# A change to a kernel

A Trainium2 kernel in raw Bass. Each change is traced through the code before it is run; then its result is given, and at the end why.

## The inputs

From the reference program:

~~~python
D_MODEL = 1024
BATCH = 1
SEQ = 256
DEPTH = 1
DEC_BATCH = 8
DEC_SEQ = 4
PAST_LEN = 1024
PAGE_SIZE = 128
MLA_HEADS = 8
MLA_NOPE = 64
MLA_ROPE = 32
MLA_V = 64
Q_LORA = 384
KV_LORA = 256
MLA_SCALE = (MLA_NOPE + MLA_ROPE) ** -0.5
DSA_HEADS = 8
DSA_KV_HEADS = 2
DSA_HEAD_DIM = 64
DSA_SCALE = DSA_HEAD_DIM ** -0.5
IDX_HEADS = 8
IDX_DIM = 64
IDX_ROPE = 32
IDX_TOPK_MAX = 256
IDX_W_SCALE = (IDX_HEADS * IDX_DIM) ** -0.5
REL_BUCKETS = 32
REL_MAX_DIST = 128
PEER_HEADS = 8
PEER_NKEYS = 128
PEER_EXPERTS = PEER_NKEYS * PEER_NKEYS
PEER_QDIM = 256
PEER_HALF = PEER_QDIM // 2
PEER_TOPK = 16
PEER_CHUNK = 256
ROPE_THETA = 10000.0
NORM_EPS = 1e-6
Q_BLOCK = 128
SPLITS = (Q_LORA, KV_LORA, MLA_ROPE, DSA_HEADS * DSA_HEAD_DIM, DSA_KV_HEADS * DSA_HEAD_DIM,
          DSA_KV_HEADS * DSA_HEAD_DIM, IDX_HEADS * IDX_DIM, IDX_DIM, IDX_HEADS)
D_IN = sum(SPLITS)
MIX_WIDTH = MLA_HEADS * MLA_V + DSA_HEADS * DSA_HEAD_DIM
kernel_name = 'hybrid_mla_dsa_peer_step'
~~~

The reference program's inputs, by name, type and shape:

~~~text
x_prompt: float32 [1, 256, 1024]
x_sample: float32 [8, 4, 1024]
cache_ckv: float32 [1, 80, 128, 256]
cache_krope: float32 [1, 80, 128, 32]
cache_k: float32 [1, 80, 128, 2, 64]
cache_v: float32 [1, 80, 128, 2, 64]
cache_kidx: float32 [1, 80, 128, 64]
page_table: int32 [8, 8]
rel_bias: float32 [32, 8]
g_attn: float32 [1, 1024]
w_in: float32 [1, 1024, 2024]
g_q: float32 [1, 384]
w_uq: float32 [1, 384, 768]
g_kv: float32 [1, 256]
w_uk: float32 [1, 256, 8, 64]
w_uv: float32 [1, 256, 8, 64]
w_out: float32 [1, 1024, 1024]
g_ffn: float32 [1, 1024]
w_pq: float32 [1, 1024, 2048]
peer_keys: float32 [1, 8, 2, 128, 128]
peer_u: float32 [1, 16384, 1024]
peer_v: float32 [1, 16384, 1024]
g_final: float32 [1024]
~~~

## The kernel

This version passes the check below. Parts that the changes do not touch are left out, as marked.

~~~python
import math
from contextlib import ExitStack
import numpy as np
import concourse.bass as bass
from concourse import mybir
F32 = mybir.dt.float32
U32 = mybir.dt.uint32
I32 = mybir.dt.int32
ALU = mybir.AluOpType
ACT = mybir.ActivationFunctionType
AX = mybir.AxisListType
DM, SEQ, NB, NT, PAST, PAGE = 1024, 256, 8, 4, 1024, 128
NPG = PAST // PAGE
NH, NOPE, ROPE, VD = 8, 64, 32, 64
QL, KVL = 384, 256
KG, HD = 2, 64
HR = NH // KG
IDX = 64
QKD = IDX + ROPE
# ... lines 20 to 24 left out
REL_B = 32
KEYS, EXPERTS, PTOP = 128, 128 * 128, 16
P = [128, 128, NB * NT]
ROW0 = [0, 128, 256]
SPL = [QL, KVL, ROPE, NH * HD, KG * HD, KG * HD, NH * IDX, IDX, NH]
OFF = [sum(SPL[:i]) for i in range(len(SPL))]
O_CQ, O_CKV, O_KR, O_QB, O_KB, O_VB, O_QI, O_KI, O_WI = OFF
DIN = sum(SPL)
# ... lines 33 to 36 left out
TAKEN = -3e38
GU = 1156
# ... lines 39 to 45 stand in the diff
CW = 256
RU, RV, RD = 7, 9, 4
PAIR = 2
WIDE = 128 // PAIR
RC = 8 * PAIR
GELU_LAG, SUM_LAG, V_LAG = 3, 6, 5
# ... lines 52 to 54 left out
CHOOSE, EARLY = 2, 44
PRELOADED = 4
SLOTS = [128, 128, 32]
BASE = [sum(SLOTS[:t]) for t in range(3)]
FRONT = 5 * W_IN + 4 * W_HEADS + 8 * W_PQ + 16 * CHOOSE
# ... lines 60 to 65 stand in the diff
for n in range(sum(SLOTS)):
    places = [*range(RU), *(RU + i for i, (a, b) in enumerate(U_GUESTS) if a <= n <= b)]
    last = {p: max([m for m in range(n) if U_PLACE[m] == p], default=-1) for p in places}
    U_PLACE.append(min(places, key=lambda p: (last[p], p)))
# ... lines 70 to 81 left out
    V_PLACE[n], V_USE[n] = V_LAST[n] % RV, V_LAST[n] // RV + 1
STAIR = 16 + 15 * 8
# ... lines 84 to 89 stand in the diff
        def sb(name, shape, dt=F32):
            return ctx.enter_context(nc.sbuf_tensor(name, shape, dt))
        def sem(name):
            return ctx.enter_context(nc.semaphore(name))
        ident = sb("ident", [128, 128])
        ropet = sb("ropet", [128, 3, 64])
        wide_c = sb("wide_consts", [128, WIDE_C])
        tri, sel32, sel64 = wide_c[:, 0:256], wide_c[:, 256:288], wide_c[:, 288:288 + WIDE]
        iota16 = wide_c[:, 352:368]
        newmask, rowsum = (wide_c[:, at:at + GRP * 32].rearrange("p (g c) -> p g c", g=GRP) for at in (368, 432))
        first_u = sb("first_u", [128, DM])
        g_turned = sb("g_attn_turned", [128, 8])
# ... lines 102 to 108 stand in the diff
        rep_fan, eps = wide_c[0:64, 496:752], wide_c[:, 752:753]
        rep = rep_fan[0:32, :].rearrange("p (b c) -> p b c", b=NB)
        w_uq = sb("w_uq_sb", [128, 3, NH * QKD])
        uk_t = sb("uk_t", [128, HR, KVL])
# ... lines 113 to 120 left out
        eid = [sb(f"eid{t}", [128, SLOTS[t]], U32) for t in range(3)]
        gate = [sb(f"gate{t}", [128, SLOTS[t]]) for t in range(3)]
        ckv_nat = sb("ckv_nat", [128, 3, KVL])
# ... lines 124 to 127 left out
        small = sb("small", [128, 128 + NB * NPG])
# ... lines 129 to 145 left out
        mix_f = sb("mix_t", [128, 1024])
        xn2 = mix_f
        mix_t = [mix_f[:, 0:8 * P[t]].rearrange("p (k n) -> p k n", k=8) for t in range(3)]
        ql_f = sb("ql_t", [128, 2048])
# ... lines 150 to 153 left out
        cq_t = qn_t[:, 0:3, :]
        qp_t = [qb_t, qn_t]
        shared = sb("shared", [128, SHARED])
# ... lines 157 to 175 left out
        cqn = region("cqn", 128, QL)
# ... lines 177 to 211 left out
        sc = region("sc", 128, 4, KEYS)
        sv = region("sv", 128, 16, PTOP)
        si = region("si", 128, 16, PTOP)
        si_u = region("si_u", 128, 16, PTOP).bitcast(U32)
        cv = region("cv", 128, NH, PTOP)
        ci = region("ci", 128, NH, PTOP).bitcast(U32)
        ca = region("ca", 128, NH, PTOP).bitcast(U32)
        ea = region("ea", 128, NH * PTOP)
        eb = region("eb", 128, NH * PTOP)
        eu = region("eu", 128, NH * PTOP).bitcast(U32)
        gt = region("gt", 128, NH, PTOP)
        placed = si.bitcast(U32)
        pa, pb = ca, carve(shared, 2176, 128, NH, PTOP).bitcast(U32)
# ... lines 225 to 230 stand in the diff
        upper_keys = keys_t[:, 8:16, :].rearrange("p a b -> p (a b)")
        OUT_0 = [xr_odd[:, :], upper_keys, guest[:, 0:1024], guest[:, 1024:2048]]
# ... lines 233 to 235 left out
        zs = [z, z, bias_df[0:32, 0:DIN]]
        loose = [first_u[:, :], more_u[:, :], more_v[:, :], g_fin[:, :]]
        z2_kept = [f[:, :, :].rearrange("p a b -> p (a b)") for f in spread]
        junk = [z[:, 0:DM], shared[:, 0:DM], shared[0:32, 2 * DM:3 * DM]]
# ... lines 240 to 247 stand in the diff
        xr = [xr_even[:, :], xr_odd[:, :]]
        banks = [ctx.enter_context(nc.psum_tensor(f"bank{i}", [128, 512], F32)) for i in range(NRING)]
        bank_full = [sem(f"bank{i}_full") for i in range(NRING)]
        bank_free = [sem(f"bank{i}_free") for i in range(NRING)]
        turn = {}
        def take(pe, name):
            n = turn[name] = len(turn)
            if n >= NRING:
                pe.wait_ge(bank_free[n % NRING], n // NRING)
            return banks[n % NRING]
        def full(ins, name):
            ins.then_inc(bank_full[turn[name] % NRING], 1)
        def ready(eng, name):
            n = turn[name]
            eng.wait_ge(bank_full[n % NRING], n // NRING + 1)
            return banks[n % NRING]
        def drained(ins, name):
            ins.then_inc(bank_free[turn[name] % NRING], 1)
        def read_done(eng, name):
            n = turn[name]
            eng.wait_ge(bank_free[n % NRING], n // NRING + 1)
        class Signal:
            def __init__(self, name, steps, unit=1):
                self.sem, self.unit, self.sent = sem(name), unit, 0
                self.at = {k: i + 1 for i, k in enumerate(steps)}
            def send(self, ins, step):
                self.sent += 1
                assert self.at[step] == self.sent, (self.at, step)
                ins.then_inc(self.sem, self.unit)
# ... lines 277 to 290 stand in the diff
        small_w_in = sem("small_w_in")
        x_in = [sem(f"x{t}_in") for t in tiles]
        y_out = sem("y_stored")
        w_in_slot = [sem(f"w_slot{i}_in") for i in range(4)]
# ... lines 295 to 298 left out
        page_ids_in = sem("page_ids_in")
        idx_in = [sem(f"index_pages{b}_in") for b in range(2)]
        lat_in = [sem(f"latent_pages{i}_in") for i in range(3)]
        kv_in = [sem(f"kv_pages{i}_in") for i in range(4)]
        scr_d_out, scr_s_out, bias_in = sem("scratch_d_out"), sem("scratch_s_out"), sem("bias_in")
        bias_row_out = sem("bias_row_stored")
        stored_z = sem("stored_z")
        x_root_ready = Signal("x_root_ready", tiles)
        cq_ready = Signal("cq_ready", tiles)
# ... lines 308 to 318 left out
        queries_ready = sem("sample_queries_ready")
# ... lines 320 to 328 left out
        first_pair_scored = sem("first_two_heads_of_a_quad_scored")
        gate_sub = sem("gate_sub")
        gate_exp = sem("gate_exp")
        slots_ready = sem("slots_ready")
        chain_v, chain_a = sem("vector_chain"), sem("scalar_chain")
        links = {"v": 0, "a": 0}
        def link(eng, ins):
            k, s = {id(nc.vector): ("v", chain_v), id(nc.scalar): ("a", chain_a)}[id(eng)]
            links[k] += 1
            ins.then_inc(s, 1)
            eng.wait_ge(s, links[k])
        def place(n):
# ... lines 341 to 350 left out
        def lodged(eng, w, c):
            i = [k for k in range(4) if (w, c) in LODGED[k]][0]
            eng.wait_ge(lodge_in[i], 16 * (LODGED[i].index((w, c)) + 1))
            return lodge_view(lodge[i], w, c)
        u_in = [sem(f"u{i}_in") for i in range(RU + 2)]
        v_in = [sem(f"v{i}_in") for i in range(RV + len(V_END))]
        dots_done = sem("dots_done")
        spread_done, sums_done = sem("spread_weights_of_quads_done"), sem("sums_of_quads_done")
        bias_s_in = sem("sample_bias_in")
# ... lines 360 to 362 left out
        class Experts:
# ... lines 364 to 371 left out
            def advance(self, w):
                self.weight += w
                self.log.append((self.t, w))
                assert self.weight <= SHARES[self.t], (self.t, self.weight)
                first, end = FIRST_SLOT[self.t:self.t + 2]
                until = first + (end - first) * self.weight // SHARES[self.t] - self.lag
                while self.n < until:
                    self.slot(max(self.t - 1, 0), self.n)
                    self.n += 1
            def closer(self, lag):
                first, end = FIRST_SLOT[self.t:self.t + 2]
# ... lines 383 to 388 left out
        T = nc.tensor
        V = nc.vector
        A = nc.scalar
        def mm(o, l, r, start=True, stop=True):
            return T.matmul(o, lhsT=l, rhs=r, start=start, stop=stop, skip_group_check=True)
        def tr(o, i):
# ... lines 395 to 414 stand in the diff
                full(i, ("z", c, t))
            def next_tiles_z(c, first, end):
# ... lines 417 to 458 left out
            experts = Experts("PE", sum_slot, SUM_LAG)
# ... lines 460 to 785 left out
            def first_wo_product(c, first, end):
                b = banks[turn["wo", c, 0] % NRING] if first else take(pe, ("wo", c, 0))
                if c == 0:
                    pe.wait_ge(out_0_in, 16 * 4)
# ... lines 790 to 811 left out
            def first_query_product():
                pe.wait_ge(first_pq_in, 32)
                pe.wait_ge(keys_in, 16)
# ... lines 815 to 831 left out
            def query_product(c, t):
                n = P[t]
                b = take(pe, ("pq", c, t))
                for half in range(2 if t == 2 else 0):
                    w = chunk_wait((t, "pq", 2 * c + half))
# ... lines 837 to 841 left out
                for q in range(4 if t < 2 else 0):
                    if (c, t) == (1, 0):
                        pe.wait_ge(pq_1_in, 16 * 4)
                        w = [quarter(PQ_1, q // 2, k) for k in range(8)]
                    else:
                        w = lodged(pe, "pq", c)[:, q // 2, :, :] if t == 0 else chunk_wait((t, "pq", 2 * c + q // 2))
                        w = [w[:, k, :] for k in range(8)]
                    j = q % 2
                    for k in range(8):
                        i = mm(b[:, q * n:(q + 1) * n], w[k][:, j * 128:(j + 1) * 128], xt[t][:, k, 0:n], k == 0, k == 7)
# ... lines 852 to 857 stand in the diff
                read_done(pe, ("pq", c, t))
                if t == 2:
# ... lines 860 to 875 left out
                if (c, t) == (2, 0):
                    pe.wait_ge(keys_in, 32)
                b = take(pe, ("sc", c, t))
# ... lines 879 to 888 stand in the diff
                    cq_turn(0)
                z_product(0, c)
# ... lines 891 to 896 stand in the diff
            for t in tiles:
                experts.front(t)
                heads_part(t)
                if t < 2:
                    if t == 0:
                        pe.wait_ge(consts_in, CONSTS_IN)
# ... lines 903 to 922 left out
                for c in range(4):
# ... lines 924 to 929 left out
                        query_product(c, t)
# ... lines 931 to 937 stand in the diff
            experts.rest(2)
# ... lines 939 to 944 left out
        def _(act):
            def copy(name, o, i, last=True, scale=1.0):
# ... lines 947 to 957 stand in the diff
                z1_kept_done.send(A.activation(o, acc[:, 512 * (c % 2):512 * (c % 2) + ZC[c]], ACT.Copy, scale=x_root[1]), c)
# ... lines 959 to 979 left out
            experts = Experts("Activation", gelu_slot, GELU_LAG)
            share = experts.share
            def root(step, cols=slice(4, 5)):
                s = small[0:P[step[1]], cols]
                square_ready.wait(act, step)
                root_ready.send(A.activation(s, s, ACT.Sqrt), step)
            def y_root(t):
# ... lines 987 to 990 left out
                act.wait_ge(sums_done, (BASE[t] + SLOTS[t]) // PAIR)
# ... lines 992 to 1002 left out
            def split(a, m, n):
                return a.rearrange("p (a b) -> p a b", a=m)[:, :, 0:n]
# ... lines 1005 to 1009 left out
            def index_relus(t):
                for g in range(HG[t]):
# ... lines 1012 to 1014 left out
                    drained(A.activation(relu[g % 2][:, :], b[:, :], ACT.Relu), ("idx", t, g))
                    share(1)
# ... lines 1017 to 1023 stand in the diff
                    cq_evac(t)
# ... lines 1025 to 1128 left out
            def sample():
# ... lines 1130 to 1160 left out
                def folded(kind, g):
                    k = ready(act, (kind + "fold", g))
                    for c in range(2):
# ... lines 1164 to 1167 left out
                        else:
                            half = slice(c * 64, c * 64 + 64)
# ... lines 1170 to 1198 left out
            def gate_exps(t, p):
                h, m = PARTS[t][p]
                g = gt[:, h:h + m, :]
                act.wait_ge(gate_sub, CHOSEN[t] + p + 1)
# ... lines 1203 to 1218 left out
            for t in tiles:
                root(("x", t), slice(5 + t, 6 + t))
# ... lines 1221 to 1227 stand in the diff
                b = ready(act, ("z", c, 0))
                copy(("z", c, 0), z[:, c * 512:c * 512 + ZC[c]], b[:, 0:ZC[c]], scale=x_root[0])
# ... lines 1230 to 1234 left out
            for t in tiles:
# ... lines 1236 to 1247 left out
                if t == 0:
                    act.wait_ge(consts_in, CONSTS_IN)
# ... lines 1250 to 1299 left out
        def _(dve):
            def dot_slot(t, n):
# ... lines 1302 to 1304 left out
                V.tensor_tensor_reduce(out=u, in0=u, in1=xr[j], scale=1.0, scalar=0.0,
                                       op0=ALU.mult, op1=ALU.add, accum_out=dots[:, k:k + 1]).then_inc(dots_done, 1)
# ... lines 1307 to 1314 left out
            experts = Experts("DVE", dot_slot, 0)
# ... lines 1316 to 1322 left out
            def norm(src, gain, o, col):
                a = small[0:src.shape[0], col:col + 1]
                return V.scalar_tensor_tensor(out=o, in0=src, scalar=a, in1=gain, op0=ALU.mult, op1=ALU.mult)
            def rms(src, gain, o, step, sig, t):
                square_ready.send(mean_square(src, DM, 4, o), step)
                root_ready.wait(dve, step)
# ... lines 1329 to 1332 left out
            def rope(t, src, heads, stride, o, o_stride):
# ... lines 1334 to 1355 left out
            def copies(t):
                n, zt = P[t], zs[t]
# ... lines 1358 to 1362 left out
            def norms(t):
                n, zt = P[t], zs[t]
                z_q, z_kv = zt[0:n, O_CQ:O_CQ + QL], zt[0:n, O_CKV:O_CKV + KVL]
                mean_square(z_q, QL, 0, cqn[0:n, :])
# ... lines 1367 to 1374 stand in the diff
                if t == 0:
# ... lines 1376 to 1378 left out
                else:
# ... lines 1380 to 1385 stand in the diff
                post_ready.send(copies(t) if t else i, t)
                link(V, rope(t, zt[0:n, O_QI:O_QI + 1], NH, IDX, qq[0:n, 0, 0:1], QKD))
# ... lines 1388 to 1410 left out
            def prompt(t):
# ... lines 1412 to 1414 left out
                first = mask
                for g in range(HG[t]):
                    read_done(dve, ("idx", t, g))
                    for j in range(hp):
# ... lines 1419 to 1421 left out
                        first = iscore[:, 0:nk]
# ... lines 1423 to 1428 left out
                def best(r):
                    src = iwork[:, 0:nk] if r else iscore[:, 0:nk]
                    link(V, V.max(small[:, 24:32], src))
                    link(V, V.match_replace(out=iwork[:, 0:nk], in_to_replace=small[:, 24:32], in_values=src,
                                            imm_value=TAKEN))
# ... lines 1434 to 1437 left out
                def add_mask(g):
# ... lines 1439 to 1442 left out
                    hs = slice(4 * g, 4 * g + 4)
                    link(V, V.tensor_tensor(bias_and_mask[:, hs, :], bias_d[:, hs, 128:256], free(iscore, (0, 4), (1, 128)), ALU.add))
                steps = [(k, g) for k in "md" for g in range(HG[t])]
                def logits(n, kind, g):
# ... lines 1447 to 1451 left out
                    if kind == "m":
                        add = free(mask, (0, hp), (1, nk))
# ... lines 1454 to 1516 left out
                    drained(V.tensor_scalar(relu_s[g], k[:, :], 0.0, wcol[:, g:g + 1], ALU.max, ALU.mult), ("is", b, g))
# ... lines 1518 to 1600 left out
            def top16(score, work, values, index, last=None):
# ... lines 1602 to 1608 left out
                if last:
                    drained(i, last)
# ... lines 1611 to 1619 left out
            def best_keys(t, h0, m, name):
                n, b = 128, ready(dve, name)
                top16([b[0:n, j * 128:(j + 1) * 128] for j in range(2 * m)], [sc[0:n, j, :] for j in range(2 * m)],
                      [sv[0:n, 2 * h0 + j, :] for j in range(2 * m)], [si_u[0:n, 2 * h0 + j, :] for j in range(2 * m)], name)
            def choose(t, p, pause):
                n, (h0, m) = 128, PARTS[t][p]
                hs = slice(h0, h0 + m)
                ks = slice(16 * h0, 16 * (h0 + m))
                pause()
                V.tensor_tensor(cand[:, 0:m, 0:16], free(sv[:, 2 * h0, 0:1], (32, m), (0, 16)),
                                free(sv[:, 2 * h0 + 1, 0:1], (32, m), (1, 16)), ALU.add)
                link(V, V.tensor_tensor(cand[:, 0:m, 16:STAIR].rearrange("p h (a b) -> p h a b", b=8),
                                        free(sv[:, 2 * h0, 1:2], (32, m), (1, 15), (0, 8)),
                                        free(sv[:, 2 * h0 + 1, 0:1], (32, m), (0, 15), (1, 8)), ALU.add))
                c_ = [cand[0:n, h, :] for h in range(m)]
                top16(c_, c_, [cv[0:n, h0 + h, :] for h in range(m)], [ci[0:n, h0 + h, :] for h in range(m)])
                pause()
                V.tensor_tensor(gt[0:n, hs, :], cv[0:n, hs, :], free(cv[0:n, h0, 0:1], (PTOP, m), (0, PTOP)),
                                ALU.subtract).then_inc(gate_sub, 1)
                for half, step in enumerate((1024.0, 128.0)):
                    V.scalar_tensor_tensor(out=free(placed[:, 2 * h0 + half, 0:1], (32, m), (1, 16)), in0=free(iota16[:, 0:1], (0, m), (1, 16)),
                                           scalar=step, in1=free(si_u[:, 2 * h0 + half, 0:1], (32, m), (1, 16)), op0=ALU.mult, op1=ALU.add)
                link(V, V.tensor_scalar(pa[:, hs, :], ci[:, hs, :], 0x1F8, 7, ALU.bitwise_and, ALU.logical_shift_left))
                V.scalar_tensor_tensor(out=pb[:, hs, :], in0=pa[:, hs, :], scalar=2048.0, in1=pa[:, hs, :],
                                       op0=ALU.is_ge, op1=ALU.mult)
                link(V, V.tensor_scalar(pa[:, hs, :], pa[:, hs, :], 1024.0, 0.0, ALU.subtract, ALU.max))
                link(V, V.scalar_tensor_tensor(out=pb[:, hs, :], in0=ci[:, hs, :], scalar=128.0, in1=pb[:, hs, :],
                                               op0=ALU.mult, op1=ALU.subtract))
                for half, (place, e) in enumerate(((pa, ea), (pb, eb))):
                    link(V, V.tensor_tensor(free(hot[:, 0, 0:1], (256, m), (16, PTOP), (1, 16)),
                                            free(place[:, h0, 0:1], (16, m), (1, PTOP), (0, 16)),
                                            free(placed[:, 2 * h0 + half, 0:1], (32, m), (0, PTOP), (1, 16)), ALU.bitwise_xor))
                    link(V, V.tensor_reduce(out=e[:, ks], in_=hot[:, 0:16 * m, :], axis=AX.X, op=ALU.min))
                    if half == 0:
                        pause()
                for j, q in SPREAD[t]:
# ... lines 1656 to 1661 stand in the diff
                gates = gt[:, :, :].rearrange("p h k -> p (h k)")
                for j, q in SPREAD[t]:
                    i = V.tensor_tensor(by_head(laid(t, p, j, q, gate[t]), m), by_head(picked(t, p, j, q, gates), m),
# ... lines 1665 to 1671 stand in the diff
            def picked(t, p, j, q, a):
                (h0, m), w, every = PARTS[t][p], PART[t], 128 // PART[t]
# ... lines 1674 to 1677 left out
            def x_turned(t):
                for c in range(2):
# ... lines 1680 to 1686 stand in the diff
                square_ready.send(mean_square(x_in_sb[t][0:n, :], DM, 5 + t, junk[t]), ("x", t))
                if t == 0:
# ... lines 1689 to 1691 left out
                if t == 2:
                    link(V, i)
                    for q in range(1, 4):
# ... lines 1695 to 1706 stand in the diff
                post(t)
                if t < 2:
                    if t == 0:
                        dve.wait_ge(consts_in, CONSTS_IN)
# ... lines 1711 to 1715 left out
                for c in (0, 1) if t else (1, 0):
# ... lines 1717 to 1722 left out
                    drained(i, ("wo", c, t))
# ... lines 1724 to 1726 left out
                if t == 0:
                    b = ready(dve, ("x2", 0, 0))
                    drained(V.tensor_tensor(xt[0][:, 0:4, :], b[:, :].rearrange("p (a b) -> p a b", a=4),
# ... lines 1730 to 1732 left out
                for c in range(4):
# ... lines 1734 to 1743 left out
                    elif c:
                        for i in range(2 if c == 1 else 0):
                            experts.advance(CHOOSE)
                        best_keys(t, 2 * c, 2, ("sc", c, t))
# ... lines 1748 to 1756 stand in the diff
                if t:
                    experts.rest(t - 1)
# ... lines 1759 to 1764 left out
            assert handovers["PE"] == handovers["Activation"] == handovers["DVE"]
            for t in (1, 2):
# ... lines 1767 to 1777 stand in the diff
                                ).then_inc(bias_in, 16)
            def fetch_v(n):
# ... lines 1780 to 1784 left out
                if n == END_X:
                    pool.wait_ge(sums_done, BASE[2] // PAIR + 1)
                elif n in V_END:
                    pool.wait_ge(dots_done, max(m for m in range(N_SLOTS) if U_PLACE[m] == V_END[n]) + 1)
                elif n >= RV:
                    pool.wait_ge(sums_done, V_LAST[n] // PAIR + 1)
# ... lines 1791 to 1793 left out
                ).then_inc(v_in[V_PLACE[n]], 16)
            for t in tiles:
# ... lines 1796 to 1802 stand in the diff
                        pool.wait_ge(sums_done, 1)
                    if n == U_GUESTS[1][0]:
                        pool.wait_ge(sums_done, BASE[1] // PAIR + 1)
                    if U_LAST[n] >= 0:
                        pool.wait_ge(dots_done, U_LAST[n] + 1)
                    nc.gpsimd.indirect_dma_start(
                        out=u_ring[U_PLACE[n]], out_offset=None, in_=inp["peer_u"],
                        in_offset=bass.IndirectOffsetOnAxis(ap=eid[t][:, j:j + 1], axis=0)).then_inc(u_in[U_PLACE[n]], 16)
# ... lines 1811 to 1815 left out
        def _(sp):
            def load(o, i, s):
                sp.dma_start(o, i).then_inc(s, 16)
# ... lines 1819 to 1836 stand in the diff
                else:
                    load(lodge[i].rearrange("p (h c) -> p h c", h=2),
# ... lines 1839 to 1858 left out
            def store_rows(t):
                n, zt = P[t], zs[t]
# ... lines 1861 to 1891 left out
            def output(t):
                y_ready.wait(sp, t)
                if t < 2:
# ... lines 1895 to 1910 stand in the diff
                load(o, i, consts_in)
# ... lines 1912 to 1954 left out
            sp.dma_start(zs[2], scr_z2).then_inc(z_in, 16)
# ... lines 1956 to 1966 left out
            for h in range(NH):
                sp.dma_start(bias_s[h * NT:(h + 1) * NT, 0:PAST + NT],
                             bass.AP(scr_s.tensor, h * NT * WS + NT - 1, [[WS - 1, NT], [1, PAST + NT]])).then_inc(bias_s_in, 16)
# ... lines 1970 to 1998 left out
def shape_constants():
    f = np.float32
    pos = np.concatenate([np.arange(SEQ), np.tile(PAST + np.arange(NT), NB)]).astype(f)
# ... lines 2002 to 2011 stand in the diff
    ht = np.arange(32) % NT
# ... lines 2013 to 2022 left out
    rope = np.zeros((3 * 128, 64), f)
    rope[0:288] = np.concatenate([cos, cos, -sin, sin], 1)
    tri = np.where(col <= np.arange(128)[:, None], 0, NEG)
    c = {
        "ident": np.eye(128),
        "rope": rope.reshape(3, 128, 64).transpose(1, 0, 2),
        "wide": np.concatenate([tri, sel, np.tile(np.arange(16), (128, 1)), newmask.reshape(128, -1), rowsum.reshape(128, -1),
# ... lines 2030 to 2036 stand in the diff
    a = {k: np.asarray(v) for k, v in inputs.items()}
    def columns(w):
        return w.reshape(8, 128, -1, CW).transpose(2, 1, 0, 3).reshape(-1, 128, 8 * CW)
    w_in = a["w_in"][0].reshape(8, 128, DIN)
    a["w_in"] = np.concatenate([w_in[:, :, 512 * c:512 * c + n].transpose(1, 0, 2).reshape(128, -1) for c, n in enumerate(ZC)], 1)
    half = NH * VD
    mixed = a["w_out"][0, half:].reshape(KG, HR, HD, DM).transpose(1, 0, 2, 3).reshape(half, DM)
    a["g_attn"] = a["g_attn"][0].reshape(8, 128).T
    a["g_ffn_turned"] = a["g_ffn"][0].reshape(8, 128).T
# ... lines 2046 to 2051 stand in the diff
    a["peer_keys"] = a["peer_keys"][0].transpose(3, 0, 1, 2).reshape(128, 2 * NH, KEYS)
    pool = a["cache_k"].shape[1]
# ... lines 2054 to 2068 left out
def kernel(**inputs):
# ... lines 2070 to 2072 left out
    arrays, inp, cst, out = {}, {}, {}, {}
    laid = laid_out(inputs)
    for name in INPUTS:
        a = np.ascontiguousarray(laid[name])
        arrays[f"in_{name}"] = a
        inp[name] = nc.dram_tensor(f"in_{name}", a.shape, mybir.dt.from_np(a.dtype), kind="ExternalInput").ap()
    inp["peer_u"], inp["peer_v"] = (inp[n].rearrange("l e d -> (l e) d") for n in ("peer_u", "peer_v"))
    for name, a in shape_constants().items():
        arrays[f"const_{name}"] = a
        cst[name] = nc.dram_tensor(f"const_{name}", a.shape, F32, kind="ExternalInput").ap()
    for name, shape in OUTPUTS.items():
        out[name] = nc.dram_tensor(f"out_{name}", shape, F32, kind="ExternalOutput").ap()
    scr_b = nc.dram_tensor("bias_rows", (NH, GU), F32, kind="Internal").ap()
# ... lines 2086 to 2091 left out
~~~

## The check

Each version is built for the chip and then run in the instruction-level simulator with its race detector on. The run must end, and the outputs must be finite and agree with the reference within bounds. A version can fail by a data race, a semaphore race, a deadlock, NaN or inf, wrong values, a read of memory that it has not written, or a refusal by the build. The simulator fills memory that was never written with NaN and refuses most reads of bytes that still belong to an earlier tile.

## Change 1, to the kernel above

~~~diff
--- before.py
+++ after.py
@@ -39,7 +39,7 @@
 WIDE_C, SHORT_C = 753, 33
 WD = 383
 WS = 1031
-FIRST_IN, HOT_IN, NORM_IN, POST_IN, CONSTS_IN = 16 * 2, 16 * 2, 16 * 3, 16 * 2, 16 * 5
+POST_IN, CONSTS_IN = 16 * 3, 16 * 5
 NRING = 4
 SHARED = 4800
 NW = 2
@@ -60,6 +60,8 @@
 SHARES = [18 * CHOOSE, FRONT + 12 + 9 * W_PROMPT, FRONT - 8 * CHOOSE + 3 * W_INDEX + 2 * STEPS * sum(W_MID.values())]
 PARTS = [[(0, 1), (1, 1), (2, 2), (4, 2), (6, 2)], [(2 * c, 2) for c in range(4)], [(0, 1), (1, 1)]]
 STARTS = [[16 * h for h, _ in p] for p in PARTS]
+STARTS[0].insert(1, 8)
+GIVEN = [sum(len(p) for p in STARTS[:t]) for t in range(3)]
 CHOSEN = [sum(len(p) for p in PARTS[:t]) for t in range(3)]
 U_GUESTS = [(24, 118), (144, sum(SLOTS) - 1)]
 U_PLACE, U_LAST, U_USE = [], [], []
@@ -84,6 +86,18 @@
 FIRST_SLOT = [0, EARLY, 128, 256]
 def free(ap, *dims):
     return bass.AP(ap.tensor, ap.offset, [list(ap.ap[0])] + [list(d) for d in dims])
+def bucket_runs():
+    dist = np.maximum(PAST + NT - 1 - np.arange(GU), 0)
+    nf = np.maximum(dist, 1).astype(np.float32)
+    large = 16 + (np.log(nf / np.float32(16)) / np.float32(math.log(8.0)) * np.float32(16)).astype(np.int32)
+    bucket = np.where(dist < 16, dist, np.minimum(large, REL_B - 1))
+    runs = []
+    for j, b in enumerate(bucket.tolist()):
+        if runs and runs[-1][0] == b:
+            runs[-1][2] += 1
+        else:
+            runs.append([b, j, 1])
+    return runs
 def build(nc, inp, cst, out, scr_b, scr_d, scr_s, scr_z2):
     ctx = ExitStack()
     with ctx:
@@ -102,7 +116,7 @@
         g_ffn_turned = sb("g_ffn_turned", [128, 8])
         g_ffn = sb("g_ffn_sb", [128, DM])
         g_fin = sb("g_fin_sb", [128, DM])
-        g_q = sb("g_q_sb", [128, QL])
+        g_q = sb("g_q_sb", [128, 3])
         g_kv = sb("g_kv_sb", [128, KVL])
         short_c = sb("short_consts", [32, SHORT_C])
         newmask_i, ones = short_c[:, 0:32], short_c[:, 32:33]
@@ -225,6 +239,7 @@
         q_pre = [shared[:, 2304 + 128 * i:2432 + 128 * i] for i in range(2)]
         cand = ql_f[:, 0:2 * STAIR].rearrange("p (h c) -> p h c", h=2)
         hot = ql_f[:, 512:1024].rearrange("p (s c) -> p s c", c=16).bitcast(U32)
+        first_cand, first_hot = shared[:, 2304:2304 + STAIR], shared[:, 2440:2696].bitcast(U32)
         lodge = [rows_f[:, 0:4096], rows_f[:, 4096:8192], rows_f[:, 8192:12288], wflat[:, :]]
         LODGED = [[("in", 0)], [("in", 1)], [("in", 2)], [("in", 3), ("pq", 2), ("pq", 3)]]
         guest = shared[:, SHARED - 2048:SHARED]
@@ -240,8 +255,7 @@
         x_root = [small[0:128, 5 + t:6 + t] for t in range(3)]
         x_in_sb = [x[0], x[1], shared[0:32, DM:2 * DM]]
         xt_in = [xt[0], rows_f[:, 12288:13312].rearrange("p (k n) -> p k n", k=8), xt_2[:, :].rearrange("p (k n) -> p k n", k=8)]
-        hot_u = ql_f[0:32, 0:GU]
-        relb = small[0:32, 120:128]
+        rel_t = mix_f[0:NH, 0:REL_B]
         bias_row = bias_df[0:NH, 0:GU]
         acc = ctx.enter_context(nc.psum_tensor("acc", [128, DM], F32))
         xr_even = ctx.enter_context(nc.psum_tensor("xr_even", [128, DM], F32))
@@ -277,14 +291,15 @@
             def wait(self, eng, step):
                 eng.wait_ge(self.sem, self.at[step] * self.unit)
         tiles = [0, 1, 2]
-        first_in = sem("first_consts_in")
-        w_in_half = sem("first_half_of_w_in_0_in")
+        ident_in, first_in, rel_in = sem("ident_in"), sem("g_attn_in"), sem("rel_bias_in")
+        w_in_quarter, w_in_half = sem("first_quarter_of_w_in_0_in"), sem("second_quarter_of_w_in_0_in")
+        w_uq_in, bias_row_ready = sem("w_uq_in"), sem("bias_row_ready")
         consts_in = sem("consts_in")
         z1_done = Signal("z_columns_of_tile_1_multiplied", range(4))
         z1_kept_done = Signal("z_columns_of_tile_1_evacuated", range(4))
-        hot_in, post_in, keys_in = sem("hot_in"), sem("post_consts_in"), sem("keys_in")
+        post_in, keys_in = sem("post_consts_in"), sem("keys_in")
         lodge_in = [sem(f"lodge{i}_in") for i in range(4)]
-        norm_in, out_0_in, pq_1_in = sem("norm_consts_in"), sem("first_half_of_w_out_in"), sem("second_block_of_w_pq_in")
+        g_q_in, out_0_in, pq_1_in = sem("g_q_in"), sem("first_half_of_w_out_in"), sem("second_block_of_w_pq_in")
         first_pq_in = sem("first_pq_in")
         loose_in, g_fin_in = sem("second_half_of_w_out_in"), sem("g_fin_in")
         z2_out, z_in = sem("z2_stored"), sem("z_loaded")
@@ -395,20 +410,16 @@
             return T.transpose(o, i, ident[0:i.shape[0], 0:i.shape[0]])
         @block.tensor
         def _(pe):
-            def bias_rows():
-                pe.wait_ge(hot_in, HOT_IN)
-                for c in range(3):
-                    w = min(512, GU - 512 * c)
-                    b = take(pe, ("bias", c))
-                    full(mm(b[0:NH, 0:w], relb, hot_u[:, c * 512:c * 512 + w]), ("bias", c))
             def z_product(t, c):
                 if c == 0:
-                    pe.wait_ge(w_in_half, 16)
+                    pe.wait_ge(w_in_quarter, 16)
                     w = lodge_view(lodge[0], "in", 0)
                 else:
                     w = lodged(pe, "in", c)
                 b = take(pe, ("z", c, t))
                 for k in range(8):
+                    if (c, k) == (0, 2):
+                        pe.wait_ge(w_in_half, 16)
                     if (c, k) == (0, 4):
                         lodged(pe, "in", 0)
                     i = mm(b[0:P[t], 0:ZC[c]], xt_in[t][:, k, :], w[:, k, 0:ZC[c]], k == 0, k == 7)
@@ -852,6 +863,8 @@
                     if t and q == 1:
                         w_even_used.send(i, (t, "pq", 2 * c))
                         share(W_PQ)
+                    if (c, t) == (1, 0) and q < 2:
+                        experts.advance(CHOOSE)
                 full(i, ("pq", c, t))
                 if t:
                     share(W_PQ)
@@ -879,10 +892,9 @@
                 for j in range(4):
                     i = mm(b[0:n, j * 128:(j + 1) * 128], qp_t[c % 2][:, j, 0:n], keys_t[:, 4 * c + j, :])
                 full(i, ("sc", c, t))
-            pe.wait_ge(first_in, FIRST_IN)
+            pe.wait_ge(ident_in, 16)
             pe.wait_ge(x_in[0], 16)
             transpose_x(0, "x")
-            bias_rows()
             read_done(pe, ("x", 0, 1))
             for c in range(4):
                 if c == 3:
@@ -891,6 +903,7 @@
                 if c in (1, 2):
                     pe.wait_ge(x_in[c], 16)
                     transpose_x(c, "x")
+            pe.wait_ge(w_uq_in, 16)
             pe.wait_ge(post_in, POST_IN)
             read_done(pe, ("x", 1, 1))
             read_done(pe, ("x", 2, 1))
@@ -931,7 +944,7 @@
                     if t == 1 or t == 2 and c % 2:
                         for i in range(4):
                             share(CHOOSE)
-                    for i in range((6, 2, 4, 6)[c] if t == 0 else 0):
+                    for i in range((4, 2, 4, 6)[c] if t == 0 else 0):
                         experts.advance(CHOOSE)
                 if t:
                     experts.rest(t - 1)
@@ -947,11 +960,6 @@
                 c = A.activation(o, i, ACT.Copy, scale=scale)
                 if last:
                     drained(c, name)
-            def bias_rows():
-                for c in range(3):
-                    w = min(512, GU - 512 * c)
-                    b = ready(act, ("bias", c))
-                    copy(("bias", c), bias_row[:, c * 512:c * 512 + w], b[0:NH, 0:w])
             def keep_z1(c):
                 z1_done.wait(act, c)
                 o = z[:, c * 512:c * 512 + ZC[c]]
@@ -1017,7 +1025,10 @@
             def cq_evac(t):
                 n = P[t]
                 b = ready(act, ("cq", t))
-                copy(("cq", t), cq_t[:, :, 0:n], split(b[:, 0:3 * n], 3, n))
+                if t == 0:
+                    act.wait_ge(g_q_in, 16)
+                for j in range(3):
+                    copy(("cq", t), cq_t[:, j, 0:n], b[:, j * n:(j + 1) * n], j == 2, g_q[:, j:j + 1])
             def heads_part(t):
                 n, r0 = P[t], ROW0[t]
                 if t:
@@ -1221,7 +1232,6 @@
                 if t < 2:
                     x_root_ready.wait(act, t)
                 if t == 0:
-                    bias_rows()
                     b = ready(act, ("z", 0, 0))
                     copy(("z", 0, 0), z[:, 0:512], b[:, :], scale=x_root[0])
             for c in range(1, 4):
@@ -1367,8 +1377,10 @@
                 square_ready.send(mean_square(z_kv, KVL, 1, ckv_nat[0:n, t, :]), ("z", t))
                 root_ready.wait(dve, ("z", t))
                 link(V, V.reciprocal(small[0:n, 0:2], small[0:n, 0:2]))
-                cq_ready.send(norm(z_q, g_q[0:n, :], cqn[0:n, :], 0), t)
-                norm(z_kv, g_kv[0:n, :], ckv_nat[0:n, t, :], 1)
+                cq_ready.send(V.tensor_scalar(cqn[0:n, :], z_q, small[0:n, 0:1], None, ALU.mult), t)
+            def latents(t):
+                n, zt = P[t], zs[t]
+                norm(zt[0:n, O_CKV:O_CKV + KVL], g_kv[0:n, :], ckv_nat[0:n, t, :], 1)
                 link(V, rope(t, zt[0:n, O_KR:O_KR + 1], 1, 32, kk[0:n, IDX:IDX + 1], 32))
             def post(t):
                 n, zt = P[t], zs[t]
@@ -1380,6 +1392,7 @@
                     dve.wait_ge(z_in, 16)
                 if t:
                     norms(t)
+                    latents(t)
                 link(V, rope(t, zt[0:n, O_KI:O_KI + 1], 1, 32, kk[0:n, 0:1], 32))
                 V.tensor_copy(kk[0:n, 32:IDX], zt[0:n, O_KI + 32:O_KI + IDX])
                 i = V.tensor_scalar(small[0:n, 16:24], zt[0:n, O_WI:O_WI + NH], IDX_W, None, ALU.mult)
@@ -1656,6 +1669,11 @@
                     i = V.scalar_tensor_tensor(out=laid(t, p, j, q, eid[t]), in0=picked(t, p, j, q, ea), scalar=float(KEYS),
                                                in1=picked(t, p, j, q, eb), op0=ALU.mult, op1=ALU.add)
                 i.then_inc(slots_ready, 1)
+                share_gates(t, p)
+                pause()
+            def share_gates(t, p):
+                n, (h0, m) = 128, PARTS[t][p]
+                hs = slice(h0, h0 + m)
                 dve.wait_ge(gate_exp, CHOSEN[t] + p + 1)
                 link(V, V.tensor_reduce(out=small[0:n, 96:96 + m], in_=gt[0:n, hs, :], axis=AX.X, op=ALU.add))
                 link(V, V.reciprocal(small[0:n, 104:104 + m], small[0:n, 96:96 + m]))
@@ -1665,7 +1683,61 @@
                                         free(small[PART[t] * j:PART[t] * (j + 1), 104:105], (1, m), (0, PTOP // (128 // PART[t]))),
                                         ALU.mult)
                 link(V, i)
-                pause()
+            def first_choice():
+                b = ready(dve, ("sc", "a", 0))
+                score = [b[:, 128 * j:128 * j + 128] for j in range(2)]
+                keys = [sc[:, j, :] for j in range(2)]
+                for j in range(2):
+                    i = V.max(sv[:, j, 0:8], score[j])
+                link(V, i)
+                for j in range(2):
+                    i = V.max_index(si_u[:, j, 0:8], sv[:, j, 0:8], score[j])
+                V.tensor_tensor(first_cand[:, 0:8], free(sv[:, 0, 0:1], (0, 8)), sv[:, 1, 0:8], ALU.add)
+                link(V, V.tensor_tensor(first_cand[:, 16:72].rearrange("p (a b) -> p a b", b=8), free(sv[:, 0, 1:2], (1, 7), (0, 8)),
+                                        free(sv[:, 1, 0:1], (0, 7), (1, 8)), ALU.add))
+                pick_eight(0, 72)
+                locate(0, 8)
+                for j in range(2):
+                    i = V.match_replace(out=keys[j], in_to_replace=sv[:, j, 0:8], in_values=score[j], imm_value=TAKEN)
+                drained(i, ("sc", "a", 0))
+                read_done(dve, ("sc", "a", 0))
+                for j in range(2):
+                    i = V.max(sv[:, j, 8:16], keys[j])
+                link(V, i)
+                for j in range(2):
+                    V.max_index(si_u[:, j, 8:16], sv[:, j, 8:16], keys[j])
+                V.match_replace(out=first_cand[:, 0:72], in_to_replace=cv[:, 0, 0:8], in_values=first_cand[:, 0:72], imm_value=TAKEN)
+                V.tensor_tensor(first_cand[:, 72:STAIR].rearrange("p (a b) -> p a b", b=8), free(sv[:, 0, 8:9], (1, 8), (0, 8)),
+                                free(sv[:, 1, 0:1], (0, 8), (1, 8)), ALU.add)
+                i = V.tensor_scalar(first_cand[:, 8:16], sv[:, 1, 8:16], sv[:, 0, 0:1], None, ALU.add)
+                link(V, i)
+                pick_eight(8, STAIR)
+                V.tensor_tensor(gt[:, 0, :], cv[:, 0, :], free(cv[:, 0, 0:1], (0, PTOP)), ALU.subtract).then_inc(gate_sub, 1)
+                locate(8, 16)
+                share_gates(0, 0)
+            def pick_eight(first, w):
+                k = slice(first, first + 8)
+                link(V, V.max(cv[:, 0, k], first_cand[:, 0:w]))
+                link(V, V.max_index(ci[:, 0, k], cv[:, 0, k], first_cand[:, 0:w]))
+            def locate(first, m):
+                k = slice(first, first + 8)
+                for half, step in enumerate((1024.0, 128.0)):
+                    V.scalar_tensor_tensor(out=placed[:, half, 0:m], in0=iota16[:, 0:m], scalar=step, in1=si_u[:, half, 0:m],
+                                           op0=ALU.mult, op1=ALU.add)
+                link(V, V.tensor_scalar(pa[:, 0, k], ci[:, 0, k], 0x1F8, 7, ALU.bitwise_and, ALU.logical_shift_left))
+                V.scalar_tensor_tensor(out=pb[:, 0, k], in0=pa[:, 0, k], scalar=2048.0, in1=pa[:, 0, k], op0=ALU.is_ge, op1=ALU.mult)
+                link(V, V.tensor_scalar(pa[:, 0, k], pa[:, 0, k], 1024.0, 0.0, ALU.subtract, ALU.max))
+                link(V, V.scalar_tensor_tensor(out=pb[:, 0, k], in0=ci[:, 0, k], scalar=128.0, in1=pb[:, 0, k], op0=ALU.mult, op1=ALU.subtract))
+                for half, (place, e) in enumerate(((pa, ea), (pb, eb))):
+                    o = first_hot[:, 128 * half:128 * half + 8 * m].rearrange("p (k c) -> p k c", c=m)
+                    link(V, V.tensor_tensor(o, free(place[:, 0, first:first + 1], (1, 8), (0, m)),
+                                            free(placed[:, half, 0:1], (0, 8), (1, m)), ALU.bitwise_xor))
+                    link(V, V.tensor_reduce(out=e[:, k], in_=o, axis=AX.X, op=ALU.min))
+                for j, q in SPREAD[0]:
+                    i = V.scalar_tensor_tensor(out=eid[0][WIDE * q:WIDE * q + WIDE, first + j:first + 8:PAIR],
+                                               in0=ea[WIDE * j:WIDE * j + WIDE, first + q:first + 8:PAIR], scalar=float(KEYS),
+                                               in1=eb[WIDE * j:WIDE * j + WIDE, first + q:first + 8:PAIR], op0=ALU.mult, op1=ALU.add)
+                i.then_inc(slots_ready, 1)
             PART, SPREAD = [WIDE, WIDE, 128], [[(0, 0), (0, 1), (1, 0), (1, 1)]] * 2 + [[(0, 0)]]
             def by_head(a, m):
                 return a.rearrange("p (h k) -> p h k", h=m)
@@ -1680,7 +1752,7 @@
                     b = ready(dve, ("x", t, c))
                     drained(V.tensor_tensor(xt_in[t][:, 4 * c:4 * c + 4, :], b[:, 0:4 * P[t]].rearrange("p (a b) -> p a b", a=4),
                                             free(g_turned[:, 4 * c:4 * c + 1], (1, 4), (0, P[t])), ALU.mult), ("x", t, c))
-            dve.wait_ge(first_in, FIRST_IN)
+            dve.wait_ge(first_in, 16)
             for t in tiles:
                 n = P[t]
                 dve.wait_ge(x_in[t], 16)
@@ -1695,12 +1767,13 @@
                         i = V.tensor_copy(x_root[2][32 * q:32 * q + 32, :], x_root[2][0:32, :])
                 x_root_ready.send(i, t)
             x_turned(1)
-            dve.wait_ge(norm_in, NORM_IN)
             read_done(dve, ("z", 1, 0))
             norms(0)
             x_turned(2)
             read_done(dve, ("z", 2, 0))
             link(V, copies(0))
+            dve.wait_ge(post_in, POST_IN)
+            latents(0)
             for t in tiles:
                 n = P[t]
                 experts.front(t)
@@ -1748,9 +1821,8 @@
                         choose(t, c + 1, lambda: experts.advance(CHOOSE))
                     else:
                         replicate(0, [1])
-                        best_keys(t, 0, 1, ("sc", "a", 0))
-                        ready(dve, ("pq", "b", 0))
-                        choose(t, 0, lambda: None)
+                        link(V, V.memset(first_cand[:, 8:16], TAKEN))
+                        first_choice()
                         replicate(0, [0])
                         best_keys(t, 1, 1, ("sc", "b", 0))
                         choose(t, 1, lambda: experts.advance(CHOOSE))
@@ -1767,11 +1839,16 @@
                 assert sum(w for u, w in handovers["DVE"] if u == t) == SHARES[t], (t, sum(w for u, w in handovers["DVE"] if u == t))
         @block.gpsimd
         def _(pool):
-            read_done(pool, ("bias", 2))
+            pool.wait_ge(rel_in, 16)
+            for b, first, n in bucket_runs():
+                i = nc.gpsimd.tensor_copy(bias_row[:, first:first + n], free(rel_t[:, b:b + 1], (0, n)))
+            i.then_inc(bias_row_ready, 1)
+            pool.wait_ge(bias_row_ready, 1)
             nc.gpsimd.dma_start(scr_b, bias_row).then_inc(bias_row_out, 16)
             pool.wait_ge(bias_row_out, 16)
             nc.gpsimd.dma_start(scr_s.rearrange("(h t) c -> h t c", h=NH), bass.AP(scr_b.tensor, 0, [[GU, NH], [0, NT], [1, WS]])
                                 ).then_inc(scr_s_out, 16)
+            pool.wait_ge(lodge_in[3], 16)
             nc.gpsimd.dma_start(scr_d, bass.AP(scr_b.tensor, GU - 384, [[0, 128], [GU, NH], [1, WD]])).then_inc(scr_d_out, 16)
             pool.wait_ge(scr_d_out, 16)
             nc.gpsimd.dma_start(bias_d[:, :, :], bass.AP(scr_d.tensor, 127, [[NH * WD - 1, 128], [WD, NH], [1, 256]])
@@ -1796,7 +1873,7 @@
                 for j in range(SLOTS[t]):
                     n = BASE[t] + j
                     if j in STARTS[t]:
-                        pool.wait_ge(slots_ready, CHOSEN[t] + STARTS[t].index(j) + 1)
+                        pool.wait_ge(slots_ready, GIVEN[t] + STARTS[t].index(j) + 1)
                     if n in (2, 6):
                         z1_done.wait(pool, {2: 0, 6: 1}[n])
                     if n == U_GUESTS[0][0]:
@@ -1819,18 +1896,19 @@
             def bcast(src, n):
                 return bass.AP(src.tensor, src.offset, [[0, 128], [1, n]])
             sp.dma_start(x[0][:, :], inp["x_prompt"][0, 0:128, :]).then_inc(x_in[0], 16)
-            load(ident[:, :], cst["ident"], first_in)
+            load(ident[:, :], cst["ident"], ident_in)
+            load(rel_t, inp["rel_bias"], rel_in)
             load(g_turned[:, :], inp["g_attn"], first_in)
-            norm_consts = [(ropet[:, :, :], cst["rope"]), (g_q[:, :], bcast(inp["g_q"], QL)), (g_kv[:, :], bcast(inp["g_kv"], KVL))]
-            post_consts = [(w_uq[:, :, :], inp["w_uq"]), (uk_t[:, :, :], inp["w_uk"])]
-            assert 16 * len(norm_consts) == NORM_IN and 16 * len(post_consts) == POST_IN
+            post_consts = [(ropet[:, :, :], cst["rope"]), (g_kv[:, :], bcast(inp["g_kv"], KVL)), (uk_t[:, :, :], inp["w_uk"])]
+            assert 16 * len(post_consts) == POST_IN
             consts = [(g_ffn_turned[:, :], inp["g_ffn_turned"]), (wide_c[:, :], cst["wide"]), (short_c[:, :], cst["short"]), (g_ffn[:, :], bcast(inp["g_ffn"], DM)),
                       (w_uv[:, :, :], inp["w_uv"])]
             assert 16 * len(consts) == CONSTS_IN
             def lodge_columns(w, c):
                 i = [k for k in range(4) if (w, c) in LODGED[k]][0]
                 if (w, c) == ("in", 0):
-                    load(lodge[0][:, 0:2048], inp["w_in"][:, 0:2048], w_in_half)
+                    load(lodge[0][:, 0:1024], inp["w_in"][:, 0:1024], w_in_quarter)
+                    load(lodge[0][:, 1024:2048], inp["w_in"][:, 1024:2048], w_in_half)
                     load(lodge[0][:, 2048:4096], inp["w_in"][:, 2048:4096], lodge_in[0])
                 elif w == "in":
                     load(lodge[i][:, 0:8 * ZC[c]], inp["w_in"][:, 4096 * c:4096 * c + 8 * ZC[c]], lodge_in[i])
@@ -1895,16 +1973,14 @@
                     sp.dma_start(out["y_p"][t * 128:(t + 1) * 128, :], xn2[:, :]).then_inc(y_out, 16)
                 for q in range(0 if t < 2 else 2):
                     sp.dma_start(out["y_s"][:, 256 * q:256 * q + 256], xn2[32 * q:32 * q + 32, 0:256]).then_inc(y_out, 16)
-            load(relb, inp["rel_bias"], hot_in)
-            load(hot_u, cst["hot"], hot_in)
             lodge_columns("in", 0)
             lodge_columns("in", 1)
             load(x[1][:, :], inp["x_prompt"][0, 128:256, :], x_in[1])
             load(x_in_sb[2], inp["x_sample"].rearrange("b t d -> (b t) d"), x_in[2])
             lodge_columns("in", 2)
-            for o, i in norm_consts:
-                load(o, i, norm_in)
+            load(g_q[:, :], inp["g_q"], g_q_in)
             lodge_columns("in", 3)
+            load(w_uq[:, :, :], inp["w_uq"], w_uq_in)
             for o, i in post_consts:
                 load(o, i, post_in)
             for o, i in consts:
@@ -2002,10 +2078,6 @@
     inv = (f(10000.0) ** (-np.arange(16, dtype=f) / f(16))).astype(f)
     ang = pos[:, None] * inv
     cos, sin = np.cos(ang).astype(f), np.sin(ang).astype(f)
-    dist = np.maximum(PAST + NT - 1 - np.arange(GU), 0)
-    nf = np.maximum(dist, 1).astype(f)
-    large = 16 + (np.log(nf / f(16)) / f(math.log(8.0)) * f(16)).astype(np.int32)
-    bucket = np.where(dist < 16, dist, np.minimum(large, REL_B - 1))
     col = np.arange(256)[None, :] - 128
     r = np.arange(32)
     b, t = r // NT, r % NT
@@ -2030,7 +2102,6 @@
                                 np.concatenate([rep.reshape(32, -1), np.tile(fan, (1, 2)), np.zeros((64, 256))], 0),
                                 np.full((128, 1), EPS)], 1),
         "short": np.concatenate([newmask_i, np.ones((32, 1))], 1),
-        "hot": np.arange(REL_B)[:, None] == bucket[None, :],
     }
     return {k: np.ascontiguousarray(v, dtype=f) for k, v in c.items()}
 def laid_out(inputs):
@@ -2046,6 +2117,8 @@
     a["w_out"] = columns(np.concatenate([a["w_out"][0, 0:half], mixed], 0))
     a["w_out_last"] = a["w_out"][2:4].reshape(2, 128, 8, CW).transpose(1, 2, 0, 3).reshape(128, -1)
     a["w_pq"] = columns(a["w_pq"][0])
+    a["rel_bias"] = a["rel_bias"].T
+    a["g_q"] = a["g_q"].reshape(3, 128).T
     a["w_uk"] = a["w_uk"][0].reshape(KVL, HR, 128).transpose(2, 1, 0)
     a["w_uq"] = a["w_uq"][0].reshape(3, 128, -1).transpose(1, 0, 2)
     a["w_uv"] = a["w_uv"][0].reshape(2, 128, -1).transpose(1, 0, 2)
~~~

### Trace

1. The hunks, in order.
- Constants: `POST_IN` becomes 48; `FIRST_IN`, `HOT_IN`, `NORM_IN` go.
- `STARTS[0]` gains 8; `GIVEN` is new.
- `bucket_runs()` moves the bucket table into the builder.
- `g_q` becomes [128, 3].
- `first_cand`, `first_hot` are carved from `shared[:, 2304:2696]`.
- `rel_t = mix_f[0:8, 0:32]` replaces `hot_u`, `relb`.
- New semaphores: `ident_in`, `rel_in`, `w_in_quarter`, `w_uq_in`, `bias_row_ready`, `g_q_in`.
- PE: `bias_rows` goes; `z_product` waits per quarter; two `advance(CHOOSE)` move into `query_product(1, 0)`; waits on `ident_in`, `w_uq_in`; (6,2,4,6) becomes (4,2,4,6).
- ACT: `bias_rows` goes; `cq_evac` scales by `g_q[:, j]`.
- DVE: `norms` splits off `latents`; `share_gates`, `first_choice`, `pick_eight`, `locate`; the `norm_in` wait becomes `post_in`; a memset precedes `first_choice`.
- Pool: copies build `bias_row`; wait on `lodge_in[3]`; `GIVEN` in the slot wait.
- SP and host: loads regrouped, `rel_bias` and `g_q` transposed.

2. Slot counts. `STARTS[0]` = [0, 8, 16, 32, 64, 96], so `GIVEN` = [0, 6, 10]. Tile 0 raises `slots_ready` twice in `locate` and four times in `choose` (p = 1..4): six. `locate(0, 8)` fills `eid[0]` columns 0..7, which Pool reads after value 1; columns 8..15 follow value 2. Tile 1 begins at 7. `gate_sub` still rises once per part, matching `CHOSEN` = [0, 5, 9].

3. PE hand-overs in tile 0: before 6+2+4+6 = 18, now 4+2+4+6 plus q = 0, 1 = 18, equal to `SHARES[0]`. Every entry is `(0, CHOOSE)`, so the logs agree. The total before the end of c = 1 is unchanged; two of the advances now come after PE holds bank `("pq", 1, 0)`. `sum_slot` lies in left-out lines, so what those slots wait for is not printed.

4. First weights. A 512-column k-slice puts k = 0, 1 in `lodge[0][:, 0:1024]`, k = 2, 3 in 1024:2048, k = 4..7 above. The waits stand at k = 0 (`w_in_quarter`), k = 2 (`w_in_half`), k = 4 (`lodge_in[0]`), one DMA per semaphore. `ident_in`, `first_in`, `g_q_in`, `w_uq_in` each carry one DMA and are awaited at 16; `post_in` carries three and is awaited at 48.

5. Constants on DVE. `norms(0)` no longer reads `g_q`, `g_kv` or `ropet`; `latents(0)` reads `g_kv` and `ropet`, after `dve.wait_ge(post_in, POST_IN)`. `latents` reads `small[:, 1]`, written by a linked reciprocal. For t > 0 it runs directly behind `norms(t)`, as the same instructions did. For t = 0, `latents(0)` now follows `link(V, copies(0))`; the body of `copies` and the t == 0 branch of `post` are left out. `latents(0)` ends in a link, so any later DVE signal covers it. `g_q[p, j]` = g[128j + p] matches latent row p of block j in the turned `cq`.

6. The Pool copies. They read `rel_t`, after `rel_in`, and write disjoint column runs of `bias_row` on partitions 0..7 in SBUF, which GpSimd may do. The counter sits on the last copy only. The Trainium skill's "GPSIMD Engine Reference" gives partitions 0..15 to core 0 and warns only about different cores, and "PSUM — Partial Sum Buffer" calls the GpSimd queue strict FIFO; one core does all copies, so `bias_row_ready` covers them before the DMA. Values: `bias_row[h, j]` = rel[bucket[j], h], as the one-hot product gave. `mix_f` is rewritten later; tile 0's logits need `bias_d`, which arrives by `bias_in` downstream of the copies, but the first writer of `mix_f[0:8, 0:32]` is left out. `bias_df` is also `zs[2]`, loaded by an SP DMA whose waits are left out and not changed by the diff. `lodge_in[3]` at 16 is passed through once more DMAs land, but Pool's wait only delays and was reachable from the first load; `lodged` awaits the same value.

7. What went with the `else` branch? `ready(dve, ("pq", "b", 0))` is removed. It made DVE wait until PE finished product `("pq", "b", 0)` before `choose(t, 0)` wrote `cand` and `hot` in `ql_f`. DVE never drained that bank there, so the wait guarded memory that this product reads. The new buffers avoid `ql_f` until `choose(t, 1)`, which follows `ready` on `("sc", "b", 0)`, and that comes after the b product. The `ql_f` side is therefore closed.

8. Who else owns the new place? `q_pre[0]` = `shared[:, 2304:2432]`, `q_pre[1]` = 2432:2560. `first_cand` = 2304:2440 (STAIR = 136) covers all of `q_pre[0]` and 8 columns of `q_pre[1]`; `first_hot` = 2440:2696 covers the rest of `q_pre[1]`. The memset writes 2312:2320, inside `q_pre[0]`, after `replicate(0, [1])` and before `ready(dve, ("sc", "a", 0))`. The name and the two 128-column halves fit the turned queries for the early score products, but no printed line reads or writes `q_pre`. If it feeds `("sc", "a", 0)`, the memset would race with that write or read; if it belongs to the sample tile's spread queries (`PARTS[2]`, `PART[2] = 128`), its life starts far later. The deciding lines are left out. `pb` at 2176:2304 ends exactly where `first_cand` begins, and `guest` starts at 2752, above 2696.

9. Order inside `first_choice`. The two `max` are linked; `max_index` and both adds are followed by a link on the last add, and the DVE queue is in order. `pick_eight(0, 72)` reads columns 0:72: 0:8 and 16:72 just written, 8:16 from the linked memset, so nothing unwritten. `locate(0, 8)` writes `placed[:, half, 0:8]` from `si_u[..., 0:8]`, linked before the xor through the `pa` links. The last `eid` writes read `ea`, `eb` after linked reduces. `match_replace` out of PSUM sends `drained`, and `read_done` makes DVE await it before `max` reads `keys`. The in-place `match_replace` on 0:72 and the `tensor_scalar` on 8:16 both write 8:16 with no link between them: a same-engine write after write, in queue order, with one instruction in between. The warning in "VectorE: DVE Perf Modes" concerns reads after writes between consecutive ops; the link follows before `pick_eight(8, STAIR)` reads.

10. Values. Each of the eight best sums uses a ≤ 7 and b ≤ 7, so columns 0:8 (a = 0) and 16:72 (a = 1..7) hold them. Layout equals `cand`: index 16 + 8(a−1) + b. Index 71: 71 & 0x1F8 = 64, `pa` = 8192 − 1024 = 7·1024, `pb` = 9088 − 8192 = 7·128: a = 7, b = 7. Index 12: `pa` = 1024 → 0, `pb` = 1536 = 12·128. Index 135: `pa` = 15·1024, `pb` = 896. `first_hot` for m = 16 uses 128 columns per half, 256 in all. The TAKEN entries are overwritten or stay lowest. `eid` slices match `SPREAD[0]`: 64 partitions by 4 columns, both inputs starting on the same partition.

11. Weighing. Counts, indices and printed waits close. Space shrinks. Open points rest on left-out lines: the overlap with `q_pre`, the reuse of `mix_f`, and the moved PE advances. The riskiest printed access is the first read of `first_cand[:, 0:72]`, closed by `link(V, V.memset(first_cand[:, 8:16], TAKEN))` and the linked add. No printed line shows a fault; the forecast is a pass, with a data race on `shared[:, 2304:2560]` as the likeliest alternative.

Verdict before the run: it passes the check (chance of passing: 57 in 100).

### Result

The version failed with a data race.

~~~text
RaceCondition: Single-core race (core 0)
WRITE(shared) without proper synchronization with prior op WRITE(shared) which is DVE instruction #142, but this WRITE is only synchronized with DVE instructions through #139.
Prior Instruction I-5384 : DVE MatchReplace out=[dt.float32@shared_set+2304:[[4800, 128], [1, 72]]] in=[dt.float32@shared_set+1280:[[4800, 128], [1, 8]], dt.float32@shared_set+2304:[[4800, 128], [1, 72]]] imm_value=-3e+38 
Current Instruction I-5386 : DVE TensorScalarPtr out=[dt.float32@shared_set+2312:[[4800, 128], [1, 8]]] in=[dt.float32@shared_set+536:[[4800, 128], [1, 8]], dt.float32@shared_set+512:[[4800, 128], [1, 1]]] op0=AluOpType.add reverse0=False op1=AluOpType.bypass reverse1=False apply_transpose=False is_tensor_scalar_addr=False is_scalar_tensor_tensor=False is_tensor_tensor_scan=False negate_second_output=False  update:S[vector_chain]++1
~~~

## Trying a fix

Step 9 found this pair: `MatchReplace` #142 writes `first_cand[:, 0:72]` (2304, 72 wide), `TensorScalarPtr` writes columns 8:16 (2312), and the sync reaches only #139. Queue order does not suffice; the overwrite needs a completion wait, so the `match_replace` itself is linked.

~~~diff
--- before.py
+++ after.py
@@ -1707,5 +1707,5 @@
                 for j in range(2):
                     V.max_index(si_u[:, j, 8:16], sv[:, j, 8:16], keys[j])
-                V.match_replace(out=first_cand[:, 0:72], in_to_replace=cv[:, 0, 0:8], in_values=first_cand[:, 0:72], imm_value=TAKEN)
+                link(V, V.match_replace(out=first_cand[:, 0:72], in_to_replace=cv[:, 0, 0:8], in_values=first_cand[:, 0:72], imm_value=TAKEN))
                 V.tensor_tensor(first_cand[:, 72:STAIR].rearrange("p (a b) -> p a b", b=8), free(sv[:, 0, 8:9], (1, 8), (0, 8)),
                                 free(sv[:, 1, 0:1], (0, 8), (1, 8)), ALU.add)
~~~

The link makes DVE await the replacement before `tensor_scalar` writes 8:16, so the real sums land over TAKEN values. `link` counts itself, and its increment comes from DVE alone, so no count or deadlock changes. In `pick_eight` and `locate`, the earlier writes of what is overwritten already stand behind links. What remains is whatever the stop hid: later users of `q_pre` in left-out lines, and the PE advances moved into `query_product`. That keeps a moderate risk. Chance of passing: 80 in 100.

The patched version passed the check.

The run confirms that the completion wait closes the reported race and that no further fault shows under this check; the patched version was not run on a chip. The patch cures the fault by a real ordering. It also makes the add into `first_cand[:, 72:STAIR]` wait for `match_replace`, which that add does not need. Linking that add instead would also put a wait before `tensor_scalar`.

## Why change 1 failed

The rule comes from the message: under this check, two overlapping DVE writes need a wait or an explicit drain between them, and queue order does not count. Before the change no such refill stood here: `choose` fills `cand` in disjoint columns and links before `top16`.

Harm on a chip is not settled. The Trainium skill's "VectorE: DVE Perf Modes" measures stale reads after writes between consecutive DVE ops and says one intervening op removes them; here one op intervenes, and the case is a write after a write. If the order did break, TAKEN would replace candidates (0, 8..15).

The trace in hindsight. Step 9 reached the exact pair and dismissed it: "both write 8:16 with no link between them: a same-engine write after write, in queue order, with one instruction in between". It took queue order plus one intervening instruction to be enough for the race detector, and leaned on the fact that the cited warning concerns reads. That treats the absence of a warning as a permission.

The printed code pointed the other way. The kernel carries `link` to wait on its own engine, and the change itself links the memset of `first_cand[:, 8:16]`. Counting back from `tensor_scalar` finds the last wait on the second `max`, three instructions before `match_replace`, so nothing covers the pair.

Step 11 then named the wrong riskiest access and ranked the `q_pre` overlap of step 8 as the likely race. Its statements that the printed waits close and that no printed line shows a fault are false: both writers stand in the printed diff with no wait between them. The patched version keeps that overlap, so it is no fault under the check. The counts and indices of steps 2, 4 and 10 hold. So does the 18 of step 3 as a number of advances of weight `CHOOSE`; as a weight, `SHARES[0]` is `18 * CHOOSE` = 36.

To carry over. In raw Bass, when a new DVE sequence updates a range in place and then fills a sub-range of it, list the column ranges of every pair of writes and look for a semaphore wait or an explicit drain between them; this race detector accepts neither queue order nor an intervening instruction.
